# A change to a kernel

A Trainium2 kernel in Tile. Each change is traced through the code before it is run; then its result is given, and at the end why.

## The inputs

From the reference program:

~~~python
D_MODEL = 2048
BATCH = 1
SEQ = 256
DEPTH = 1
DEC_BATCH = 8
DEC_SEQ = 8
PAST_LEN = 2048
PAGE_SIZE = 128
D_MIX = 2 * D_MODEL
D_CONV = D_MIX // 2
D_SSM = D_MIX - D_CONV
CONF_K = 31
SSM_HEAD_DIM = 64
SSM_HEADS = D_SSM // SSM_HEAD_DIM
SSM_GROUPS = 4
SSM_STATE = 128
SSM_CONV_K = 4
SSD_CHUNK = 128
D_XBC = D_SSM + 2 * SSM_GROUPS * SSM_STATE
D_IN = 2 * D_CONV + D_SSM + D_XBC + SSM_HEADS
D_FF = 5632
FFN_CONV_K = 3
N_MOD = 6
EPS = 1e-6
kernel_name = "hymba_conformer_ssd_convffn_adaln_step"
_first_inputs = setup_inputs
_narrow_inputs = setup_inputs
~~~

The reference program's inputs, by name, type and shape:

~~~text
x_prompt: float32 [1, 256, 2048]
x_sample: float32 [8, 8, 2048]
c_prompt: float32 [1, 2048]
c_sample: float32 [8, 2048]
state_conf_conv: float32 [1, 8, 30, 2048]
state_ssm_conv: float32 [1, 8, 3, 3072]
state_ssm: float32 [1, 8, 32, 64, 128]
state_ffn_conv: float32 [1, 8, 2, 11264]
ada_w: float32 [1, 2048, 12288]
ada_b: float32 [1, 12288]
norm_mix_w: float32 [1, 2048]
norm_ffn_w: float32 [1, 2048]
w_in: float32 [1, 2048, 9248]
conf_dw_w: float32 [1, 31, 2048]
conf_dw_b: float32 [1, 2048]
conf_ln_w: float32 [1, 2048]
conf_ln_b: float32 [1, 2048]
ssm_conv_w: float32 [1, 4, 3072]
ssm_conv_b: float32 [1, 3072]
dt_bias: float32 [1, 32]
a_log: float32 [1, 32]
d_skip: float32 [1, 32]
ssm_norm_w: float32 [1, 2048]
w_out: float32 [1, 4096, 2048]
ffn_w_up: float32 [1, 2048, 11264]
ffn_dw_w: float32 [1, 3, 11264]
ffn_dw_b: float32 [1, 11264]
ffn_w_down: float32 [1, 5632, 2048]
final_norm_w: float32 [2048]
~~~

## The kernel

This version passes the check below. Parts that the changes do not touch are left out, as marked.

~~~python
from contextlib import ExitStack
import concourse.bass as bass
import concourse.tile as tile
from concourse import mybir
from concourse._compat import with_exitstack
F32 = mybir.dt.float32
F32R = mybir.dt.float32r
AF = mybir.ActivationFunctionType
ALU = mybir.AluOpType
T = 16
NPR = 256
NT = 320
NB = 8
LS = 8
H = 32
NPAIR = 44
VEC = [
    ("nmw", 16), ("adb", 96), ("nfw", 16), ("fnw", 16), ("cdw", 16 * 31), ("cdb", 16), ("lnw", 16),
    ("lnb", 16), ("scw", 24 * 4), ("scb", 24), ("dsk", 16), ("snw", 16), ("fdw", 88 * 3),
    ("fdb", 88), ("dtb", 32), ("alg", 32),
]
CST = [
    ("qmn", 128), ("one", 128), ("eps", 2), ("idn", 128), ("tri", 128), ("trs", 128),
    ("tr8", 64), ("ts8", 64), ("zm8", 64), ("pd8", 256), ("bms", 8), ("m96", 4), ("st4", 32),
]
def _offsets(table):
    out, o = {}, 0
    for name, w in table:
        out[name] = (o, w)
        o += w
    return out, o
VOFF, VTOT = _offsets(VEC)
COFF, CTOT = _offsets(CST)
V0, C0 = VOFF["nfw"][0], COFF["idn"][0]
SEGS = [(0, 1), (1, 3), (4, 4), (8, 4), (12, 4)]
KPIECE = {1: 8, 3: 2, 4: 2}
NUNIT = {1: 6, 3: 4, 4: 4}
LAST = len(SEGS) - 1
POOLED = (2, 6)
ZLEAD, ZAFTER = 4, (1, 4, 7, 10, 13)
BLOCKS = [(0, 14), (14, 14), (28, 16)]
SKEW = 2
EPS6, EPS5 = 0, 1
SBG, ZLBG, GBG, ZBG, ABG, BBG = 2.6, 5.5, 7.5, 7.5, 5.0, 5.0
GAPS, LNGAPS = (2, 1, 5), (1, 1)
OUT = (1, 2, 3, 4, 4, 2)
class Background:
    def __init__(self):
        self.items = []
        self.step = 0
    def add(self, name, gen):
        self.items.append([name, gen, 0])
    def _advance(self, it):
        try:
            r = next(it[1])
        except StopIteration:
            self.items.remove(it)
            return 0.0
        if isinstance(r, tuple):
            it[2] = self.step + r[1]
            return 0.0
        return r
    def drain(self, budget):
        spent = 0.0
        while spent < budget:
            ready = [it for it in self.items if it[2] <= self.step]
            if not ready:
                return
            spent += self._advance(ready[0])
    def finish(self, *names):
        while True:
            todo = [it for it in self.items if it[0] in names]
            if not todo:
                return
            self._advance(todo[0])
def STEP(k=1):
    return ("step", k)
@with_exitstack
def kernel_body(ctx: ExitStack, tc: tile.TileContext, A: dict):
    nc = tc.nc
    V, S, G, PE, SP = nc.vector, nc.scalar, nc.gpsimd, nc.tensor, nc.sync
    sb = ctx.enter_context(tc.tile_pool(name="sb", bufs=1))
    psp = ctx.enter_context(tc.tile_pool(name="psp", bufs=1, space=bass.MemoryType.PSUM))
    drp = ctx.enter_context(tc.tile_pool(name="drp", bufs=1, space=bass.MemoryType.DRAM))
    def acc_bank(name="acc"):
        return psp.tile([128, 512], F32, tag="acc", name=name, bufs=4)
    def ax_bank(name="ax"):
        return psp.tile([128, 512], F32, tag="ax", name=name, bufs=4)
    def scr(name="scr"):
        return sb.tile([128, 512], F32, tag="scr", name=name, bufs=2)
    cvec = sb.tile([128, VTOT], F32, tag="cvec", name="cvec")
    cst = sb.tile([128, CTOT], F32, tag="cst", name="cst")
    def cv(name, i=0, n=1):
        o, _ = VOFF[name]
        return cvec[:, o + i:o + i + n]
    def cs(name, rows=128, n=None):
        o, w = COFF[name]
        return cst[:rows, o:o + (n or w)]
    def v3(ap, b):
        return ap.rearrange("p (a b) -> p a b", b=b)
    mods = {n: sb.tile([128, T, 9], F32, tag="mod_" + n, name="mod_" + n)
            for n in ("s1", "sh1", "g1", "s2", "sh2", "g2")}
    csil = sb.tile([128, T, 32], F32, tag="csil", name="csil")
    X = [None]
    def new_x():
        X[0] = sb.tile([128, T, NT], F32, tag="X", name="X")
    def load_x(*quarters):
        for q in quarters:
            SP.dma_start(X[0][:, 4 * q:4 * q + 4, :], A["xT"][:, 4 * q:4 * q + 4, :])
    rstd_slot = lambda: sb.tile([128, NT], F32, tag="rstd", name="rstd")
    bg = Background()
    box = {}
    class Stats:
        def __init__(self):
            self.bank = ax_bank("stat")
        def add(self, t, src):
            j = t % 4
            PE.matmul(self.bank[32 * j:32 * j + 32, :NT], cs("one", n=32), src,
                      start=(t < 4), stop=(t >= 12))
        def collect(self):
            self.part = scr("statp")
            S.copy(self.part[:, :NT], self.bank[:, :NT])
        def mean(self, collect=True):
            if collect:
                self.collect()
            part = self.part
            out = ax_bank("mean")
            PE.matmul(out[:, :NT], cs("qmn"), part[:, :NT], start=True, stop=True)
            return out
        def rstd(self, eps, collect=True):
            m = self.mean(collect)
            r = rstd_slot()
            S.activation(r, m[:, :NT], AF.Sqrt, bias=cs("eps", n=2)[:, eps:eps + 1])
            V.reciprocal(r, r)
            return r
    class Sums:
        def __init__(self):
            self.acc = self.first = None
            self.tail = []
        def add(self, t, src):
            if t >= T - 2:
                self.tail.append(src)
            elif self.first is None:
                self.first = src
            elif self.acc is None:
                self.acc = sb.tile([128, NT], F32, tag="sums", name="sums")
                G.tensor_tensor(self.acc, self.first, src, op=ALU.add)
            else:
                G.tensor_tensor(self.acc, self.acc, src, op=ALU.add)
        def total(self):
            out = ax_bank("sum")
            for i, src in enumerate([self.acc] + self.tail):
                PE.matmul(out[:, :NT], cs("one"), src, start=i == 0, stop=i == len(self.tail))
            return out
        def rstd(self, eps):
            m = self.total()
            r = rstd_slot()
            S.activation(r, m[:, :NT], AF.Sqrt, scale=1.0 / 2048.0, bias=cs("eps", n=2)[:, eps:eps + 1])
            V.reciprocal(r, r)
            return r
    def new_quarter(q):
        return (sb.tile([128, 4, NT], F32R, tag=f"HQh{q}", name=f"HQh{q}"),
                sb.tile([128, 4, NT], F32R, tag=f"HQl{q}", name=f"HQl{q}"))
    def modulated(t0, n, rs, scale, shift, tmp, out, parts):
        hi, lo = parts
        o = t0 % 4
        hi, lo = hi[:, o:o + n, :], lo[:, o:o + n, :]
        tmp = tmp[:, 0:n, :]
        for k in range(n):
            out[t0 + k] = (hi[:, k, :], lo[:, k, :])
        xs_ = X[0][:, t0:t0 + n, NPR:NT].rearrange("p t (b i) -> p t b i", b=NB)
        ts_ = tmp[:, :, NPR:NT].rearrange("p t (b i) -> p t b i", b=NB)
        bc = [128, n, NB, LS]
        V.tensor_tensor(ts_, xs_, scale[:, t0:t0 + n, 1:9].unsqueeze(3).to_broadcast(bc), op=ALU.mult)
        V.tensor_tensor(tmp[:, :, NPR:NT], tmp[:, :, NPR:NT],
                        rs[:, NPR:NT].unsqueeze(1).to_broadcast([128, n, 64]), op=ALU.mult)
        V.tensor_tensor(ts_, ts_, shift[:, t0:t0 + n, 1:9].unsqueeze(3).to_broadcast(bc), op=ALU.add)
        S.copy(hi[:, :, NPR:NT], tmp[:, :, NPR:NT])
        for k in range(n):
            V.scalar_tensor_tensor(tmp[:, k, :NPR], X[0][:, t0 + k, :NPR], scale[:, t0 + k, 0:1],
                                   rs[:, :NPR], op0=ALU.mult, op1=ALU.mult)
            S.activation(hi[:, k, :NPR], tmp[:, k, :NPR], AF.Identity, bias=shift[:, t0 + k, 0:1])
            if k % 2 == 1:
                yield 1.5 if k == 1 else 0.8
        V.tensor_tensor(lo[:, :, NPR:NT], tmp[:, :, NPR:NT], hi[:, :, NPR:NT].bitcast(F32),
                        op=ALU.subtract)
        for k in range(n):
            V.scalar_tensor_tensor(lo[:, k, :NPR], tmp[:, k, :NPR], shift[:, t0 + k, 0:1],
                                   hi[:, k, :NPR].bitcast(F32), op0=ALU.add, op1=ALU.subtract)
            if k % 2 == 1:
                yield 1.0
    stream = []
    def entry(**kw):
        stream.append(kw)
    slots = [(None, 0), (None, 1), (None, 2)]
    lent = set()
    dma_next = [0]
    later = []
    def raw_extend(gen, views):
        lent.add(gen)
        slots.extend((gen, v) for v in views)
    def raw_retire(gen):
        lent.discard(gen)
        slots[:] = [v for v in slots if v[0] != gen]
    def pump(limit=None):
        while dma_next[0] < (limit or len(stream)) and slots:
            e = stream[dma_next[0]]
            w = e["w"]
            gen, view = e["slot"] = slots.pop(0)
            if gen is None:
                view = [sb.tile([128, w], F32, tag=f"raw{view}", name=f"raw{view}")]
            dma_next[0] += 1
            n = w // len(view)
            e["raw"] = lambda o, m, view=view, n=n: view[o // n][:, o % n:o % n + m]
            for i in range(0, w, n):
                m = min(n, w - i)
                SP.dma_start(e["raw"](i, m), e["src"][:, i:i + m])
            if e.get("also"):
                e["also"]()
    def release_raw(e):
        if e["slot"][0] is None or e["slot"][0] in lent:
            slots.append(e["slot"])
        pump()
    def split(e, bgq=0.0):
        if "hi" in e:
            return
        w = e["w"]
        e["hi"] = sb.tile([128, w], F32R, tag="whi", name="whi", bufs=2)
        e["lo"] = sb.tile([128, w], F32R, tag="wlo", name="wlo", bufs=2)
        hw = (w // 256) * 128
        r0, r1 = e["raw"](0, hw), e["raw"](hw, w - hw)
        S.copy(e["hi"][:, :hw], r0)
        S.copy(e["hi"][:, hw:], r1)
        E = e.get("lo_on", V)
        if bgq and E is V:
            bg.drain(bgq)
        E.tensor_tensor(e["lo"][:, :hw], r0, e["hi"][:, :hw].bitcast(F32), op=ALU.subtract)
        E.tensor_tensor(e["lo"][:, hw:], r1, e["hi"][:, hw:].bitcast(F32), op=ALU.subtract)
        if bgq and E is G:
            bg.drain(bgq)
        release_raw(e)
    def flush_later():
        for it in list(later):
            later.remove(it)
            it[1]()
    def play(e):
        if "raw" in e and not e.get("done"):
            e["done"] = True
            e["mm"](e["raw"])
            release_raw(e)
            if e.get("post"):
                e["post"]()
    def play_next(n):
        for e in stream[bg.at:dma_next[0]]:
            if n and e["kind"] == "ada" and not e.get("done"):
                play(e)
                n -= 1
    def run_stream():
        pend = []
        pump()
        wpos = [i for i, e in enumerate(stream) if e["kind"] == "w"]
        following = {}
        for a, b in zip(wpos, wpos[1:]):
            following[a] = b
        first = wpos[0]
        for n, e in enumerate(stream):
            bg.at = n
            if e["kind"] == "ada":
                play(e)
                continue
# ... lines 271 to 278 left out
                    it[1]()
            if n == first:
                split(e)
            if e.get("pre"):
                e["pre"]()
            b = e.get("bg", 3.4)
            m = following.get(n)
            if m is not None and "raw" in stream[m]:
                split(stream[m], 0.35 * b)
                bg.drain(0.65 * b)
            else:
                bg.drain(b)
            if "hi" not in e:
                split(e)
            xo = e["x"]() if callable(e["x"]) else e["x"]
            hi, lo = e["hi"], e["lo"]
            banks = []
            if e.get("product"):
                banks.append(e["product"](e["raw"], xo))
                release_raw(e)
            for gi, (bank, ks, first_k, last_k) in enumerate(e["groups"]):
                ps = bank()
                nk = len(ks)
                for ii, k in enumerate(ks):
                    s = (gi * nk + ii) * 128
                    xh, xl = xo[k]
                    st, sp = first_k and ii == 0, last_k and ii == nk - 1
                    PE.matmul(ps[:, :NT], hi[:, s:s + 128], xh, start=st, stop=False)
                    PE.matmul(ps[:, :NT], hi[:, s:s + 128], xl, start=False, stop=False)
                    PE.matmul(ps[:, :NT], lo[:, s:s + 128], xh, start=False, stop=sp)
                banks.append(ps)
                if e.get("each") and gi >= 2 and gi + 2 < len(e["groups"]):
                    e["each"](gi - 2, banks[gi - 2])
            if e.get("each"):
                for i in range(max(0, len(banks) - 4), len(banks)):
                    pend.append(lambda f=e["each"], i=i, b=banks[i]: f(i, b))
            if e.get("evac"):
                pend.append(lambda f=e["evac"], bk=banks: f(bk))
            if m is not None and "hi" not in stream[m] and "raw" in stream[m]:
                split(stream[m])
            if e.get("post"):
                e["post"]()
        for f in pend:
            f()
        flush_later()
    def once(make):
        box = []
        def get():
            if not box:
                box.append(make())
            return box[0]
        return get
    KALL = list(range(T))
    def unit(src, x, evac, **kw):
        entry(kind="w", src=src, w=2048, x=x, evac=lambda bk: evac(bk[0]),
              groups=[(acc_bank, KALL, True, True)], **kw)
    def quarter_units(srcs, x, evac, pre=None, **kw):
        gets = [once(acc_bank) for _ in range(4)]
        for q in range(4):
            entry(kind="w", src=srcs[q], w=2048, x=x,
                  evac=(lambda bk: [evac(i, b) for i, b in enumerate(bk)]) if q == 3 else None,
                  groups=[(gets[i], KALL[4 * q:4 * q + 4], q == 0, q == 3) for i in range(4)],
                  pre=(lambda q=q: pre(q)) if pre else None, **kw)
    def ada_segment_entries(si):
        t0, n = SEGS[si]
        out = []
        get = once(lambda: ax_bank("adaq"))
        kp = KPIECE[n]
        w = 64 * n
        def mm(pc):
            def go(raw):
                ps = get()
                for k2 in range(kp):
                    k = kp * pc + k2
                    for j in range(4):
                        o = (k2 * 4 + j) * w
                        PE.matmul(ps[32 * j:32 * j + 32, :w], csil[:, k, :], raw(o, w),
                                  start=(k == 0), stop=(k == 15))
            return go
        def chain():
            ps = get()
            md = scr("md")
            V.transpose(md[:, :w], ps[:, :w])
            m4 = md[:, :w].rearrange("p (s t r) -> p s t r", s=2, t=n)
            sc, sh = mods["s1"][:, t0:t0 + n, :], mods["sh1"][:, t0:t0 + n, :]
            bc = [128, n, 9]
            V.tensor_tensor(sc, m4[:, 0, :, 0:9], cv("adb", 16 + t0, n).unsqueeze(2).to_broadcast(bc), op=ALU.add)
            V.tensor_tensor(sh, m4[:, 1, :, 0:9], cv("adb", t0, n).unsqueeze(2).to_broadcast(bc), op=ALU.add)
            V.scalar_tensor_tensor(sc, sc, 1.0, cv("nmw", t0, n).unsqueeze(2).to_broadcast(bc),
                                   op0=ALU.add, op1=ALU.mult)
            yield 1.0
            if t0 % 4 == 0:
                box["parts"] = new_quarter(t0 // 4)
            box.setdefault("h", [None] * T)
            yield from modulated(t0, n, box["rstd_x"], mods["s1"], mods["sh1"], box["htmp"], box["h"], box["parts"])
        def post():
            bg.items.insert(0, [f"hq{si}", chain(), 0])
            if si == 0:
                bg.finish("hq0")
        np_ = T // kp
        for pc in range(np_):
            out.append(dict(kind="ada", src=A[f"ads{si}"][pc], w=4 * kp * w, mm=mm(pc), post=post if pc == np_ - 1 else None))
        return out
    def ada_section_entries(i, name, sec):
        out = []
        get = once(lambda: ax_bank("ada2"))
        def mm(k):
            def go(raw):
                ps = get()
                for j in range(4):
                    PE.matmul(ps[32 * j:32 * j + 32, :], csil[:, k, :], raw(512 * j, 512),
                              start=(k == 0), stop=(k == 15))
            return go
        def post():
            def go():
                ps = get()
                md = scr("md")
                V.transpose(md, ps)
                bc = [128, T, 9]
                V.tensor_tensor(mods[name], v3(md[:], 32)[:, :, 0:9],
                                cv("adb", 16 * sec, 16).unsqueeze(2).to_broadcast(bc), op=ALU.add)
                if name == "s2":
                    V.scalar_tensor_tensor(mods[name], mods[name], 1.0,
                                           cv("nfw", 0, 16).unsqueeze(2).to_broadcast(bc),
                                           op0=ALU.add, op1=ALU.mult)
            later.append([1, go])
        for k in range(16):
            out.append(dict(kind="ada", src=A["ada2"][i, k], w=2048, mm=mm(k), post=post if k == 15 else None))
        return out
    def xt_ext(tt):
        return box["extZ"][:, tt, :] if tt < 14 else box["extV"][:, tt - 14, :]
    def ext_views(ext, pad, stride):
        p = ext[:, pad:pad + NPR]
        s = ext[:, pad + NPR:pad + NPR + NB * stride].rearrange("p (b s) -> p b s", s=stride)
        return p, s[:, :, pad:pad + LS], s[:, :, 0:pad]
    def xbc_evac(tb, q):
        def go(i, bank):
            tt = tb + i
            ext = xt_ext(tt)
            p, s, st = ext_views(ext, 3, 11)
            bs = v3(bank[:, NPR:NT], LS)
            if q == 0:
                S.copy(p, bank[:, :NPR])
                S.copy(s, bs)
            else:
                V.tensor_tensor(p, p, bank[:, :NPR], op=ALU.add)
                V.tensor_tensor(s, s, bs, op=ALU.add)
            if q == LAST and i % 2 == 1:
                bg.add("xconv" if tt >= 14 else "xconvz", xbc_conv(tt - 1))
                if tt == 13:
                    SP.dma_start(A["osc"][:, 0:14, :], box["extZ"][:, :, 256:347])
                if tt == 23:
                    SP.dma_start(A["osc"][:, 14:24, :], box["extV"][:, :, 256:347])
        return go
    def xbc_conv(t0):
        if t0 == 0:
            xa = sb.tile([128, 14, 344], F32, tag="X", name="xacc")
            box["xacc"] = xa
            box["BC"] = sb.tile([128, 8, NT], F32, tag="BC", name="BC")
            box["convs"] = set()
        if t0 == 8:
            box["XS"] = sb.tile([128, T, NT], F32, tag="XS", name="XS")
        while t0 >= 12 and t0 - 12 not in box["convs"]:
            yield STEP(1)
        pair = [(tt, xt_ext(tt), box["xacc"][:, tt % 12, :]) for tt in (t0, t0 + 1)]
        for tt, ext, acc in pair:
            S.activation(acc, ext[:, 0:344], AF.Identity, scale=cv("scw", 4 * tt))
        for k in range(1, 4):
            if t0 in POOLED:
                for i, (tt, ext, acc) in enumerate(pair):
                    tap = box["xacc"][:, 12 + i, :]
                    S.activation(tap, ext[:, k:k + 344], AF.Identity, scale=cv("scw", 4 * tt + k))
                    G.tensor_tensor(acc, acc, tap, op=ALU.add)
                yield STEP(1)
                continue
            if k == 1:
                yield STEP(1)
            for tt, ext, acc in pair:
                V.scalar_tensor_tensor(acc, ext[:, k:k + 344], cv("scw", 4 * tt + k), acc,
                                       op0=ALU.mult, op1=ALU.add)
            yield 1.0
        if t0 not in POOLED:
            yield STEP(1)
        for tt, ext, acc in pair:
            dst = box["BC"][:, tt, :] if tt < 8 else box["XS"][:, tt - 8, :]
            S.activation(dst[:, :NPR], acc[:, :NPR], AF.Silu, bias=cv("scb", tt))
            S.activation(v3(dst[:, NPR:NT], LS), ext_sample_out(acc, 259, 11), AF.Silu, bias=cv("scb", tt))
        box["convs"].add(t0)
    def ext_sample_out(acc, start, stride):
        lead = stride - LS
        v = acc[:, start - lead:start - lead + NB * stride].rearrange("p (b s) -> p b s", s=stride)
        return v[:, :, lead:]
    def dt_product(raw, x):
        ps = acc_bank("dtp")
        for k0 in range(0, T, 4):
            if k0 == 12:
                bg.finish(f"hq{LAST}")
            for i in range(2):
                for k in range(k0, k0 + 4):
                    j = 32 * (k % 4)
                    PE.matmul(ps[j:j + 32, :NT], raw(32 * k, 32), x[k][i].bitcast(F32),
                              start=k < 4 and i == 0, stop=k >= 12 and i == 1)
        return ps
    def dt_evac(bank):
        dtr = scr("dtr")
        S.copy(dtr[:, :NT], bank[:, :NT])
        bg.items.insert(0, ["dt", dt_gen(dtr), 0])
    def dt_gen(dtr):
        D = box["D"]
        dtt, dA, acs, de = D["dt"], D["dA"], D["acs"], D["de"]
        yield STEP(1)
        ps = ax_bank("dtT")
        for blk in range(3):
            n = 128 if blk < 2 else 64
            PE.matmul(ps[:n, 32 * blk:32 * blk + 32], dtr[:, 128 * blk:128 * blk + n], cs("st4"), start=True, stop=True)
        G.memset(dtt, 0.0)
        p3 = v3(ps[:, :96], 32)
# ... lines 496 to 500 left out
        S.activation(e, e, AF.Exp, scale=-1.0)
        S.activation(D["ea"], cv("alg", 0, 32), AF.Exp)
        yield 0.5
        V.tensor_scalar(s, e, 2.0, None, op0=ALU.add)
        V.reciprocal(s, s)
        G.tensor_tensor(s, s, e, op=ALU.mult)
        G.tensor_tensor(s2, s, s, op=ALU.mult)
# ... lines 508 to 512 left out
        G.tensor_scalar(p, p, 1.0, 2.0, op0=ALU.add, op1=ALU.mult)
        G.tensor_tensor(p, p, s, op=ALU.mult)
        G.tensor_scalar(dtt, dtt, 0.0, None, op0=ALU.max)
        G.tensor_tensor(dtt, p, dtt, op=ALU.add)
        G.tensor_scalar(D["ea"], D["ea"], -1.0, None, op0=ALU.mult)
        G.tensor_tensor(dA, dtt, D["ea"].unsqueeze(1).to_broadcast([128, 3, 32]), op=ALU.mult)
        dam = sp[:, 0:256]
        G.tensor_tensor(v3(dam[:64], 32), dA[:64, 2, :].unsqueeze(1).to_broadcast([64, NB, 32]),
                        cs("bms", 64).unsqueeze(2).to_broadcast([64, NB, 32]), op=ALU.mult)
        yield STEP(1)
        yield STEP(2)
        ps = ax_bank("acs")
# ... lines 525 to 529 left out
        o, _ = COFF["pd8"]
# ... lines 531 to 544 left out
        ps = ax_bank("acsh")
# ... lines 546 to 552 left out
    def cblk(p):
        return box["cblk"][p % 2]
    def glu_pre(p):
        def go():
            SP.dma_start(box["cst8"][p % 2], A["cse"][p])
        return go
    def gate_evac(p):
        def go(bank):
            S.activation(box["V"][:, p, :], bank[:, :NT], AF.Sigmoid)
        return go
    def val_evac(p):
        def go(bank):
            u, st = box["cu"], box["cst8"][p % 2]
            sg = box["V"][:, p, :]
            V.tensor_tensor(u[:, 30:286], bank[:, :NPR], sg[:, :NPR], op=ALU.mult)
            V.tensor_tensor(v3(st, 38)[:, :, 30:38], v3(bank[:, NPR:NT], LS), v3(sg[:, NPR:NT], LS), op=ALU.mult)
            later.append([1, lambda: conv_begin(p)])
        return go
    def conv_begin(p):
        if p > 1:
            bg.finish(f"cconv{p - 2}")
        u, blk = box["cu"], cblk(p)
        win = bass.AP(tensor=u.tensor, offset=u.offset, ap=[u.ap[0], [LS, 32], [1, 38]])
        S.copy(blk[:, 0:32, :], win)
        flat = blk.rearrange("p b w -> p (b w)")
        S.copy(flat[:, 1216:1520], box["cst8"][p % 2])
        later.append([1, lambda: SP.dma_start(A["oconf"][p], flat[:, 1186:1520])])
        bg.add(f"cconv{p}", conf_conv(p, blk))
    def conf_conv(p, blk):
# ... lines 582 to 588 left out
        V.tensor_scalar(v3(b, LS), tap(1), w(1), None, op0=ALU.mult)
# ... lines 590 to 594 left out
        V.tensor_tensor(v, v, a, op=ALU.add)
        yield STEP(1)
        box["statv"].add(p, v)
        if p == T - 1:
            rt = sb.tile([128, 3104], F32, tag="RT", name="lnt")
# ... lines 600 to 602 left out
    def ln_gen():
# ... lines 604 to 609 left out
        st = Stats()
        sq = box["lnsq"]
        for q in range(4):
            v = Vt[:, 4 * q:4 * q + 4, :]
            E = V if q % 2 == 0 else G
# ... lines 615 to 626 left out
        for q in range(4):
            v = Vt[:, 4 * q:4 * q + 4, :]
            E = V if q % 2 == 0 else G
# ... lines 630 to 634 left out
    def z_evac(t):
        def go(bank):
            zs = scr("z")[:, :NT]
            S.copy(zs, bank[:, :NT])
            S.dma_start(box["zd"][:, t, :], zs)
        return go
    def acsb_load(dst, h0, nh, t0, n, rows):
        SP.dma_start(dst, box["acsd"][h0:h0 + nh, t0:t0 + n].unsqueeze(0).to_broadcast([rows, nh, n]))
    def ssd_prompt():
        bg.finish("xconvz", "xconv")
        R = sb.tile([128, 5120], F32, tag="X", name="ssdx")
        D, XS, BC = box["D"], box["XS"], box["BC"]
        hT = R[:, 0:2048]
        xdt = [R[:, 2048 + 512 * i:2560 + 512 * i] for i in range(2)]
        U = [v3(R[:, 3072 + 512 * i:3584 + 512 * i], 128) for i in range(2)]
# ... lines 650 to 653 left out
        def load(i):
            c, g, hh = items[i]
            acsb_load(U[i % 2], 8 * g + 4 * hh, 4, 128 * c, 128, 128)
# ... lines 657 to 709 left out
        def state(n):
            c, g = divmod(n, 4)
            ps = ax_bank("sps")
            PE.matmul(ps, bcs[n % 2][:, 0:128], xdt[n % 2], start=True, stop=True)
            hg = hT[:, 512 * g:512 * g + 512]
            if c == 0:
                S.copy(hg, ps)
            else:
                V.tensor_tensor(hg, hg, ps, op=ALU.add)
# ... lines 719 to 738 left out
    def ssd_sample_in():
        R = sb.tile([128, 5120], F32, tag="X", name="ssdq")
        D, XS, BC = box["D"], box["XS"], box["BC"]
# ... lines 742 to 747 left out
        ps = ax_bank("Btp")
# ... lines 749 to 752 left out
        ps = ax_bank("cbp")
# ... lines 754 to 804 left out
        V.tensor_tensor(xst[o], xd[r], xst[r].bitcast(F32), op=ALU.subtract)
# ... lines 806 to 813 left out
    def ssd_sample():
        D, XS, BC = box["D"], box["XS"], box["BC"]
        cpad = box["RT"][:, 2048:3072].rearrange("p (f g q w) -> p f g q w", f=2, g=4, q=4)
        RV = box["RV"] = sb.tile([128, 5120], F32, tag="RV", name="ssdv")
        hb = [RV[:, 0:2048], RV[:, 2048:4096], box["hb2"]]
        xd, yo = RV[:64, 4096:4608], RV[:, 4608:5120]
        def h0_load(i):
            if i < 8:
                SP.dma_start(hb[i % 3], A["h0"][4 * (i % 2) + i // 2])
# ... lines 823 to 826 left out
        st = box["statg"] = Sums()
        yield STEP(2)
        def add_in(g, hf):
            ps2 = ax_bank("yot")
            for k in range(4):
                PE.transpose(ps2[:, 128 * k:128 * k + 128], yo[:, 128 * k:128 * k + 128], cs("idn"))
            t0 = NPR + 32 * hf
            dst = XS[:, 4 * g:4 * g + 4, t0:t0 + 32].rearrange("p t (q i) -> p t q i", i=8)
            src = ps2[:, :].rearrange("p (t q w) -> p t q w", t=4, q=4)[:, :, :, 0:8]
            V.tensor_tensor(dst, dst, src, op=ALU.add)
        def finish_piece(g, hf):
            add_in(g, hf)
            yield 0.3
            yield from gate_part(g, NPR * hf, NPR + 64 * hf)
        def sums():
            if box["sums"]:
                q, sq = box["sums"]
                for k in range(4):
                    st.add(4 * q + k, sq[:, k, :])
                box["sums"] = None
                z_load(q + 2)
# ... lines 848 to 867 left out
    def z_load(q):
        if q < 4:
            SP.dma_start(box["zq"][q % 2], box["zd"][:, 4 * q:4 * q + 4, :])
    def gate_part(q, a, b):
        w = b - a
        t4 = slice(4 * q, 4 * q + 4)
        zq = box["zq"][q % 2]
        y, z = box["XS"][:, t4, a:b], zq[:, :, a:b]
        if a == 0:
            S.activation(zq, zq, AF.Silu)
        V.tensor_tensor(y, y, z, op=ALU.mult)
        if a:
            S.activation(zq, box["XS"][:, t4, :], AF.Square)
            box["sums"] = (q, zq)
        yield 1.2 if w > 64 else 0.4
    def b_split():
        bg.finish("ssd")
        box["b"] = []
        for q in range(4):
            hi, lo = new_quarter(q)
            for k in range(4):
                t = 4 * q + k
                y, w = box["XS"][:, t, :], cv("snw", t)
                S.activation(hi[:, k, :], y, AF.Copy, scale=w)
                V.scalar_tensor_tensor(lo[:, k, :], y, w, hi[:, k, :].bitcast(F32), op0=ALU.mult, op1=ALU.subtract)
                box["b"].append((hi[:, k, :], lo[:, k, :]))
    def x_update(t, bank, g, st=None):
        V.scalar_tensor_tensor(X[0][:, t, :NPR], bank[:, :NPR], mods[g][:, t, 0:1], X[0][:, t, :NPR],
                               op0=ALU.mult, op1=ALU.add)
        u = sb.tile([128, 64], F32, tag="u64", name="u64", bufs=2)
        V.tensor_tensor(v3(u[:], LS), v3(bank[:, NPR:NT], LS),
                        mods[g][:, t, 1:9].unsqueeze(2).to_broadcast([128, NB, LS]), op=ALU.mult)
        V.tensor_tensor(X[0][:, t, NPR:NT], X[0][:, t, NPR:NT], u, op=ALU.add)
        if st is not None:
            x_square(t, box[st])
            S.activation(X[0][:, t, :], X[0][:, t, :], AF.Copy, scale=cv("fnw", t))
    def x_square(t, stats):
        q = box["sqv"][t % len(box["sqv"])]
        S.activation(q, X[0][:, t, :], AF.Square)
        stats.add(t, q)
    def b_update(t, bank):
        r, u, g = box["rsg"], box["uv"][t % 4], mods["g1"]
        V.scalar_tensor_tensor(u[:, :NPR], bank[:, :NPR], g[:, t, 0:1], r[:, :NPR], op0=ALU.mult, op1=ALU.mult)
        V.tensor_tensor(v3(u[:, NPR:NT], LS), v3(bank[:, NPR:NT], LS),
                        g[:, t, 1:9].unsqueeze(2).to_broadcast([128, NB, LS]), op=ALU.mult)
        V.tensor_tensor(u[:, NPR:NT], u[:, NPR:NT], r[:, NPR:NT], op=ALU.mult)
        (G if t < T - 2 else V).tensor_tensor(X[0][:, t, :], X[0][:, t, :], u, op=ALU.add)
        x_square(t, box["stat2"])
    def fviews(i):
        return box["fext"][:, i, :], box["facc"][:, i, :]
    def up_evac(p, half):
        def go(bank):
            i = 2 * (p % 2) + half
            n = p + NPAIR * (1 - half)
            ext, acc = fviews(i)
            pr, s, st = ext_views(ext, 2, 10)
            if p < 2:
                G.memset(ext[:, 0:2], 0.0)
            G.tensor_copy(st, box["fst"][:, n])
            S.copy(pr, bank[:, :NPR])
            S.copy(s, v3(bank[:, NPR:NT], LS))
            if half == 1:
                bg.items.insert(0, [f"act{p}", act_gen(p), 0])
        return go
    def act_gen(p):
        sg, act = box["fsg"][:, p % 2, :], box["fact"]
        accs = []
        for half in range(2):
            n = p + NPAIR * (1 - half)
            ext, acc = fviews(2 * (p % 2) + half)
            S.activation(acc, ext[:, 0:336], AF.Identity, scale=cv("fdw", 3 * n))
            G.tensor_copy(box["nfs"][:, n, 0, :], ext[:, 256:258])
            G.tensor_copy(box["nfs"][:, n, 1:9, :], ext[:, 258:338].rearrange("p (b s) -> p b s", s=10)[:, :, 8:10])
            accs.append((n, ext, acc))
        for k in (1, 2):
            for n, ext, acc in accs:
                V.scalar_tensor_tensor(acc, ext[:, k:k + 336], cv("fdw", 3 * n + k), acc, op0=ALU.mult, op1=ALU.add)
            yield 1.0
        ng, _, ga = accs[0]
        nv, _, va = accs[1]
        S.activation(sg[:, :NPR], ga[:, :NPR], AF.Silu, bias=cv("fdb", ng))
        S.activation(v3(sg[:, NPR:NT], LS), ext_sample_out(ga, 258, 10), AF.Silu, bias=cv("fdb", ng))
        V.scalar_tensor_tensor(act[:, :NPR], va[:, :NPR], cv("fdb", nv), sg[:, :NPR], op0=ALU.add, op1=ALU.mult)
        V.scalar_tensor_tensor(v3(act[:, NPR:NT], LS), ext_sample_out(va, 258, 10), cv("fdb", nv),
                               v3(sg[:, NPR:NT], LS), op0=ALU.add, op1=ALU.mult)
        s = p % 16
        S.copy(box["ah"][:, s, :], act)
        V.tensor_tensor(box["al"][:, s, :], act, box["ah"][:, s, :].bitcast(F32), op=ALU.subtract)
        yield 1.2
    with tc.manual_schedule():
        cin = sb.tile([128, T, 32], F32, tag="scr", name="cin", bufs=2)
# ... lines 959 to 962 left out
        W0 = sb.tile([128, 3072], F32, tag="RT", name="rt0")
        box["htmp"] = W0[:, 0:1280].rearrange("p (t n) -> p t n", n=NT)
        box["spt"] = W0[:, 1280:1280 + 384]
        sst = W0[:, 1664:1664 + 576]
        zx = sb.tile([128, 14, 347], F32, tag="Z", name="extZ")
        rv = sb.tile([128, 5120], F32, tag="RV", name="rv0")
        vx = rv[:, 0:3470].rearrange("p (t n) -> p t n", n=347)
        box["extZ"], box["extV"] = zx, vx
        rx = sb.tile([128, 5, 1024], F32, tag="XS", name="rx")
        rb = sb.tile([128, 2048], F32, tag="BC", name="rb")
        raw_extend("xs", [[rx[:, 2 * i, :], rx[:, 2 * i + 1, :]] for i in range(2)] + [[rx[:, 4, :], rv[:, 3470:4494]]])
        raw_extend("bc", [[rb]])
        D = {}
        for n, shape in (("dt", [128, 3, 32]), ("dA", [128, 3, 32]), ("acs", [128, 3, 32]), ("de", [128, 3, 32]),
                         ("ea", [128, 32]), ("decp", [128, 32]), ("eap", [128, 2, 32]), ("decs", [128, 256])):
            D[n] = sb.tile(shape, F32, tag="D" + n, name="D" + n)
        box["D"] = D
        box["acsd"] = drp.tile([32, NT], F32, tag="acsd", name="acsd")
        box["zd"] = drp.tile([128, T, NT], F32, tag="zd", name="zd")
        S.activation(csil, cin, AF.Silu)
        aq = [ada_segment_entries(i) for i in range(len(SEGS))]
        st = Stats()
        for q, tag in enumerate(("HQh2", "HQl2", "HQh3", "HQl3")):
            sq = sb.tile([128, 4, NT], F32, tag=tag, name="sq" + tag)
            S.activation(sq, X[0][:, 4 * q:4 * q + 4, :], AF.Square)
            for k in range(4):
                st.add(4 * q + k, sq[:, k, :])
        box["rstd_x"] = st.rstd(EPS6)
        for q in (2, 3):
            parts = [sb.tile([128, 1024], F32, tag=f"HQ{c}{q}", name=f"r{c}{q}") for c in "hl"]
            raw_extend(f"q{q}", [parts])
        aq0 = aq[0]
        ada2 = []
        for i, (name, sec) in enumerate((("g1", 2), ("sh2", 3), ("s2", 4), ("g2", 5))):
            ada2.append(ada_section_entries(i, name, sec))
        fill = ada2[0] + ada2[1] + ada2[2]
        def fill_one():
            if fill:
                stream.append(fill.pop(0))
        stream.extend(aq0)
        hget = lambda: box["h"]
        NX = 24
        orders = ["WAAWAAWAAAWA", "WAAAAWWAAWAAWW", "AWAAWAAWAAWAWW", "AWAAWAAWAAWAWW", "WWWWWW"]
        W1 = A["w1"]
        for si, (t0, n) in enumerate(SEGS):
            nxt = list(aq[si + 1]) if si + 1 < len(SEGS) else []
            g = 0
            nt = NUNIT[n]
            for ch in orders[si]:
                if ch == "A":
                    stream.append(nxt.pop(0))
                    continue
                if (si, g) == (LAST, 0):
                    entry(kind="w", src=A["wdt"], w=512, x=hget, product=dt_product, hi=None, lo=None, groups=[],
                          evac=lambda bk: dt_evac(bk[0]), bg=SBG)
                ev = xbc_evac(nt * g, si)
                def pre(si=si, g=g, t0=t0, n=n):
                    if g == 0:
                        bg.finish(f"hq{si}")
                        if t0 + n in (8, 12):
                            raw_retire(f"q{(t0 + n) // 4}")
                    if (si, g) == (LAST, 0):
                        raw_retire("bc")
                    if (si, g) == (LAST, 1):
                        raw_retire("xs")
                    if (si, g) == (LAST, 0):
                        pads()
                entry(kind="w", src=A[f"wxs{si}"][g], w=128 * n * nt, x=hget,
                      each=ev, groups=[(acc_bank, list(range(t0, t0 + n)), True, True) for _ in range(nt)],
                      bg=SBG, pre=pre)
                g += 1
            assert g * nt == NX and not nxt
        def late_loads():
            SP.dma_start(cvec[:, V0:], A["cvec"][:, V0:])
            SP.dma_start(cst[:, C0:], A["cst"][:, C0:])
            SP.dma_start(sst, A["sst"])
        def pads():
            for ext, a, b in ((zx, 0, 14), (vx, 14, 24)):
                G.memset(ext[:, :, 0:3], 0.0)
                pad = ext[:, :, 259:347].rearrange("p t (b s) -> p t b s", s=11)[:, :, :, 0:3]
                G.tensor_copy(pad, sst[:, 24 * a:24 * b].rearrange("p (t b s) -> p t b s", b=NB, s=3))
        stream[40]["also"] = late_loads
        def glu_begin():
            bg.finish("dt", "xconvz", "xconv")
            bg.add("ssdp", ssd_prompt())
            zt = sb.tile([128, 5120], F32, tag="Z", name="zraw")
            raw_extend("z", [[zt[:, 2048 * i:2048 * i + 2048]] for i in range(2)])
            rt = sb.tile([128, 3104], F32, tag="RT", name="rt1")
            box["cblk"] = [rt[:, 1520 * i:1520 * i + 1520].rearrange("p (b w) -> p b w", w=38) for i in range(2)]
            box["cst8"] = [zt[:, 4096 + 304 * i:4400 + 304 * i] for i in range(2)]
            box["cu"] = zt[:, 4704:4990]
            G.memset(box["cu"][:, 0:30], 0.0)
            box["V"] = sb.tile([128, T, NT], F32, tag="RV", name="Vt")
        def z_unit(t, zbg=GBG):
            def pre():
                if t == T - 4:
                    raw_retire("z")
            unit(W1[32 + t], hget, z_evac(t), pre=pre, bg=zbg, **({} if t < ZLEAD else dict(lo_on=G)))
            fill_one()
        nz = 0
        for _ in range(ZLEAD):
            z_unit(nz, ZLBG)
            nz += 1
        for p in range(T):
            def pre(p=p):
                if p == 0:
                    glu_begin()
                glu_pre(p)()
# ... lines 1071 to 1074 left out
            if p in ZAFTER:
                z_unit(nz)
                nz += 1
        while nz < T:
            z_unit(nz, ZBG)
            nz += 1
        while fill:
            fill_one()
        def a_pre(q):
# ... lines 1084 to 1088 left out
            if q == 0:
                bg.finish("ssdp", *[f"cconv{p}" for p in range(T)], "ln")
                box["a"] = [None] * T
                for qq in range(4):
                    hi, lo = new_quarter(qq)
                    S.copy(hi, box["V"][:, 4 * qq:4 * qq + 4, :])
                    V.tensor_tensor(lo, box["V"][:, 4 * qq:4 * qq + 4, :], hi[:, :, :].bitcast(F32), op=ALU.subtract)
                    for k in range(4):
                        box["a"][4 * qq + k] = (hi[:, k, :], lo[:, k, :])
                bg.finish("ssdq")
                RT = sb.tile([128, 3104], F32, tag="RT", name="ssds")
                box["RT"] = RT
                box["xdts"] = RT[:64, 0:2048]
                S.copy(RT[:64, 0:2048], box["xdts0"])
                cpad = RT[:, 2048:3072].rearrange("p (f g q w) -> p f g q w", f=2, g=4, q=4)
                G.memset(RT[:, 2048:3072], 0.0)
                for f in range(2):
                    for g in range(4):
                        G.tensor_copy(cpad[:, f, g, :, 0:8],
                                      v3(box["BC"][:, 4 + g, NPR + 32 * f:NPR + 32 * f + 32], LS))
                stb = box["stb"] = sb.tile([128, 2560], F32R, tag="BC", name="stb")
                bsF, Bt = stb[:, 0:1024].rearrange("p (f n) -> p f n", f=2), box["Bts0"]
                for f in range(2):
                    r = slice(32 * f, 32 * f + 32)
                    S.copy(bsF[0:32, f, :], Bt[r])
                    S.copy(bsF[32:64, f, :], Bt[r])
                    V.tensor_tensor(bsF[64:96, f, :], Bt[r], bsF[r, f, :].bitcast(F32), op=ALU.subtract)
                zt = sb.tile([128, 5120], F32, tag="Z", name="zt")
# ... lines 1117 to 1120 left out
        WO = A["wo"]
# ... lines 1122 to 1124 left out
        def b_pre(q):
            if q == 0:
                sq = sb.tile([128, 4, NT], F32, tag="XS", name="sq")
                box["sqv"] = [sq[:, i, :] for i in range(4)]
                box["uv"] = [box["RT"][:, NT * i:NT * i + NT] for i in range(4)]
                box["last_sums"]()
            if q == 1:
                box["rsg"] = box["statg"].rstd(EPS6)
                box["stat2"] = Sums()
                for tag, size in (("RV", 5120), ("Z", 5120), ("BC", 2560)):
                    views = sb.tile([128, size], F32, tag=tag, name="raw" + tag)
                    raw_extend("b", [[views[:, 2048 * i:2048 * i + 2048]] for i in range(size // 2048)])
# ... lines 1137 to 1144 left out
        def h2_quarter(qq, r):
            yield from modulated(4 * qq, 4, r, mods["s2"], mods["sh2"], box["htmp"], box["h2"], new_quarter(qq))
        def f_pre(q):
            if q == 0:
                flush_later()
                ft = sb.tile([128, 5120], F32, tag="XS", name="ft")
# ... lines 1151 to 1153 left out
                rt = sb.tile([128, 3072], F32, tag="RT", name="rt2")
# ... lines 1155 to 1160 left out
                def meanwhile(n):
                    for _ in range(n):
                        play(todo.pop(0))
# ... lines 1164 to 1170 left out
            if q == 3:
                box["nfs"] = sb.tile([128, 88, 9, 2], F32, tag="BC", name="nfs")
                box["ah"] = sb.tile([128, 16, NT], F32R, tag="RV", name="ah")
                box["al"] = sb.tile([128, 16, NT], F32R, tag="Z", name="al")
# ... lines 1175 to 1177 left out
        def first_pairs(i, b):
            up_evac(i // 2, i % 2)(b)
        at = len(stream) + 1
        quarter_units([A["wuq"][q] for q in range(4)], h2get, first_pairs, pre=f_pre)
        stream[at:at] = between
        def up_pair(p):
            unit(A["wu"][NPAIR + p], h2get, up_evac(p, 0))
            fill_one()
            unit(A["wu"][p], h2get, up_evac(p, 1))
            fill_one()
# ... lines 1188 to 1191 left out
            def pre(kmax):
                def go():
                    bg.finish(*[f"act{p}" for p in range(kmax + 1)])
                    if last and "stat3" not in box:
                        box["stat3"] = Sums()
                        box["sqv"] = [box["rt2"][:, 2048:2368], box["rt2"][:, 2368:2688]]
                return go
# ... lines 1199 to 1232 left out
def _pack_cst():
# ... lines 1234 to 1236 left out
    def put(name, a):
        o, _ = COFF[name]
        out[:a.shape[0], o:o + a.shape[1]] = a
# ... lines 1240 to 1248 left out
    same = (i[:, None] // 8) == (i[None, :] // 8)
# ... lines 1250 to 1260 left out
    put("eps", np.tile(np.array([[1e-6, 1e-5]], np.float32), (128, 1)))
# ... lines 1262 to 1276 left out
    for i, (t0, n) in enumerate(SEGS):
# ... lines 1278 to 1282 left out
    def tiles(w, n):
        return w.reshape(w.shape[0], 128, n, 128).transpose(2, 1, 0, 3)
    def quarters(w, n):
        a = w.reshape(4, 4, 128, n // 4, 4, 128)
        return a.transpose(3, 0, 2, 4, 1, 5).reshape(n // 4, 4, 128, 2048)
    xbc = win[:, :, 6144:9216]
    xbc = np.concatenate([xbc[:, :, 2048:], xbc[:, :, :2048]], 2)
    for i, (t0, n) in enumerate(SEGS):
# ... lines 1291 to 1306 left out
    def ch(a):
        a = a.reshape(a.shape[:-1] + (-1, 128))
        return np.moveaxis(np.moveaxis(a, -1, 0), -1, 1)
# ... lines 1310 to 1331 left out
_OUT = {"oy": (128, 16, 320), "oconf": (16, 128, 334), "osc": (128, 24, 91), "ossm": (9, 128, 2048), "offn": (128, 1584)}
def kernel(**inputs):
# ... lines 1334 to 1342 left out
    for name, a in ins.items():
        arrays[f"in_{name}_dram"] = a
        aps[name] = nc.dram_tensor(f"in_{name}_dram", a.shape, _mybir.dt.from_np(a.dtype), kind="ExternalInput").ap()
    for name, shape in _OUT.items():
        aps[name] = nc.dram_tensor(f"out_{name}_dram", shape, F32, kind="ExternalOutput").ap()
# ... lines 1348 to 1365 left out
~~~

## The check

Each version is built for the chip and then run in the instruction-level simulator with its race detector on. The run must end, and the outputs must be finite and agree with the reference within bounds. A version can fail by a data race, a semaphore race, a deadlock, NaN or inf, wrong values, a read of memory that it has not written, or a refusal by the build. The simulator fills memory that was never written with NaN and refuses most reads of bytes that still belong to an earlier tile. Tile gives a tile its slot at its first write; tiles of one tag take their slots in the order in which the code first writes them, while other ready work may be reordered; a deadlock over slots is found when the kernel is built. The race detector takes semaphore waits and drains, with what follows from them, as order. Queue order serves between TensorE's matmuls and transposes, except in the row-tile case below; on another engine it does not order a compute instruction's write after an earlier compute instruction's read, whatever the distance. It also counts as data races, when nothing orders them, two engines on one PSUM bank and 32-partition quadrant, reads included; two matmuls from different row tiles of one tiling mode into one bank and quadrant; and two Pool instructions in which different Q7 cores both read or both write the same 16 partitions, the cores being counted from each operand's start partition. A wait on an engine's compute instruction covers its earlier compute instructions. Most reads of SBUF or PSUM bytes last written under another tensor's name are refused, padding included.

## Change 1, to the kernel above

~~~diff
--- before.py
+++ after.py
@@ -32,10 +32,11 @@
 VOFF, VTOT = _offsets(VEC)
 COFF, CTOT = _offsets(CST)
 V0, C0 = VOFF["nfw"][0], COFF["idn"][0]
-SEGS = [(0, 1), (1, 3), (4, 4), (8, 4), (12, 4)]
-KPIECE = {1: 8, 3: 2, 4: 2}
-NUNIT = {1: 6, 3: 4, 4: 4}
+SEGS = [(0, 1), (1, 2), (3, 4), (7, 5), (12, 4)]
+KPIECE = {1: 8, 2: 4, 4: 2, 5: 1}
+NUNIT = {1: 6, 2: 6, 4: 4, 5: 3}
 LAST = len(SEGS) - 1
+LATE = 42
 POOLED = (2, 6)
 ZLEAD, ZAFTER = 4, (1, 4, 7, 10, 13)
 BLOCKS = [(0, 14), (14, 14), (28, 16)]
@@ -133,6 +134,10 @@
             S.activation(r, m[:, :NT], AF.Sqrt, bias=cs("eps", n=2)[:, eps:eps + 1])
             V.reciprocal(r, r)
             return r
+    def busy(n):
+        ps = ax_bank("busy")
+        for _ in range(n):
+            PE.matmul(ps[:, :256], cs("one"), csil[:, 0:8, :].rearrange("p a b -> p (a b)"), start=True, stop=True)
     class Sums:
         def __init__(self):
             self.acc = self.first = None
@@ -221,16 +226,22 @@
         if e["slot"][0] is None or e["slot"][0] in lent:
             slots.append(e["slot"])
         pump()
-    def split(e, bgq=0.0):
-        if "hi" in e:
-            return
+    def split_hi(e):
         w = e["w"]
         e["hi"] = sb.tile([128, w], F32R, tag="whi", name="whi", bufs=2)
         e["lo"] = sb.tile([128, w], F32R, tag="wlo", name="wlo", bufs=2)
-        hw = (w // 256) * 128
+        hw = w // 2
+        S.copy(e["hi"][:, :hw], e["raw"](0, hw))
+        S.copy(e["hi"][:, hw:], e["raw"](hw, w - hw))
+    def split(e, bgq=0.0):
+        if "lo_done" in e or e.get("product"):
+            return
+        w = e["w"]
+        hw = w // 2
         r0, r1 = e["raw"](0, hw), e["raw"](hw, w - hw)
-        S.copy(e["hi"][:, :hw], r0)
-        S.copy(e["hi"][:, hw:], r1)
+        if "hi" not in e:
+            split_hi(e)
+        e["lo_done"] = True
         E = e.get("lo_on", V)
         if bgq and E is V:
             bg.drain(bgq)
@@ -288,8 +299,7 @@
                 bg.drain(0.65 * b)
             else:
                 bg.drain(b)
-            if "hi" not in e:
-                split(e)
+            split(e)
             xo = e["x"]() if callable(e["x"]) else e["x"]
             hi, lo = e["hi"], e["lo"]
             banks = []
@@ -314,7 +324,7 @@
                     pend.append(lambda f=e["each"], i=i, b=banks[i]: f(i, b))
             if e.get("evac"):
                 pend.append(lambda f=e["evac"], bk=banks: f(bk))
-            if m is not None and "hi" not in stream[m] and "raw" in stream[m]:
+            if m is not None and "raw" in stream[m]:
                 split(stream[m])
             if e.get("post"):
                 e["post"]()
@@ -367,14 +377,20 @@
             V.scalar_tensor_tensor(sc, sc, 1.0, cv("nmw", t0, n).unsqueeze(2).to_broadcast(bc),
                                    op0=ALU.add, op1=ALU.mult)
             yield 1.0
-            if t0 % 4 == 0:
-                box["parts"] = new_quarter(t0 // 4)
             box.setdefault("h", [None] * T)
-            yield from modulated(t0, n, box["rstd_x"], mods["s1"], mods["sh1"], box["htmp"], box["h"], box["parts"])
+            a = t0
+            while a < t0 + n:
+                b = min(t0 + n, a // 4 * 4 + 4)
+                if a % 4 == 0:
+                    box["parts"] = new_quarter(a // 4)
+                yield from modulated(a, b - a, box["rstd_x"], mods["s1"], mods["sh1"], box["htmp"], box["h"], box["parts"])
+                a = b
         def post():
             bg.items.insert(0, [f"hq{si}", chain(), 0])
             if si == 0:
+                split_hi(next(e for e in stream if e["kind"] == "w"))
                 bg.finish("hq0")
+                busy(5)
         np_ = T // kp
         for pc in range(np_):
             out.append(dict(kind="ada", src=A[f"ads{si}"][pc], w=4 * kp * w, mm=mm(pc), post=post if pc == np_ - 1 else None))
@@ -416,13 +432,15 @@
             tt = tb + i
             ext = xt_ext(tt)
             p, s, st = ext_views(ext, 3, 11)
-            bs = v3(bank[:, NPR:NT], LS)
+            run = ext[:, 27:347]
             if q == 0:
-                S.copy(p, bank[:, :NPR])
-                S.copy(s, bs)
+                (S.copy if i % 2 == 0 else V.tensor_copy)(run, bank[:, :NT])
+            elif q < LAST:
+                V.tensor_tensor(run, run, bank[:, :NT], op=ALU.add)
             else:
-                V.tensor_tensor(p, p, bank[:, :NPR], op=ALU.add)
-                V.tensor_tensor(s, s, bs, op=ALU.add)
+                V.tensor_tensor(p, run[:, :NPR], bank[:, :NPR], op=ALU.add)
+                V.tensor_tensor(s, v3(run[:, NPR:NT], LS), v3(bank[:, NPR:NT], LS), op=ALU.add)
+                G.tensor_copy(st, v3(sst[:, 24 * tt:24 * tt + 24], 3))
             if q == LAST and i % 2 == 1:
                 bg.add("xconv" if tt >= 14 else "xconvz", xbc_conv(tt - 1))
                 if tt == 13:
@@ -981,6 +999,7 @@
         box["zd"] = drp.tile([128, T, NT], F32, tag="zd", name="zd")
         S.activation(csil, cin, AF.Silu)
         aq = [ada_segment_entries(i) for i in range(len(SEGS))]
+        busy(6)
         st = Stats()
         for q, tag in enumerate(("HQh2", "HQl2", "HQh3", "HQl3")):
             sq = sb.tile([128, 4, NT], F32, tag=tag, name="sq" + tag)
@@ -1002,7 +1021,7 @@
         stream.extend(aq0)
         hget = lambda: box["h"]
         NX = 24
-        orders = ["WAAWAAWAAAWA", "WAAAAWWAAWAAWW", "AWAAWAAWAAWAWW", "AWAAWAAWAAWAWW", "WWWWWW"]
+        orders = ["WAWAWAAW", "AWAAWAAWAAAW", "AAWAAAWAAAWAAAWAAAWAAW", "AWAWAWAWAWAWAWAW", "WWWWWW"]
         W1 = A["w1"]
         for si, (t0, n) in enumerate(SEGS):
             nxt = list(aq[si + 1]) if si + 1 < len(SEGS) else []
@@ -1019,11 +1038,11 @@
                 def pre(si=si, g=g, t0=t0, n=n):
                     if g == 0:
                         bg.finish(f"hq{si}")
-                        if t0 + n in (8, 12):
-                            raw_retire(f"q{(t0 + n) // 4}")
-                    if (si, g) == (LAST, 0):
+                        if si in (2, 3):
+                            raw_retire(f"q{si}")
+                    if (si, g) == (LAST - 1, 3):
                         raw_retire("bc")
-                    if (si, g) == (LAST, 1):
+                    if (si, g) == (LAST - 1, 6):
                         raw_retire("xs")
                     if (si, g) == (LAST, 0):
                         pads()
@@ -1039,9 +1058,7 @@
         def pads():
             for ext, a, b in ((zx, 0, 14), (vx, 14, 24)):
                 G.memset(ext[:, :, 0:3], 0.0)
-                pad = ext[:, :, 259:347].rearrange("p t (b s) -> p t b s", s=11)[:, :, :, 0:3]
-                G.tensor_copy(pad, sst[:, 24 * a:24 * b].rearrange("p (t b s) -> p t b s", b=NB, s=3))
-        stream[40]["also"] = late_loads
+        stream[LATE]["also"] = late_loads
         def glu_begin():
             bg.finish("dt", "xconvz", "xconv")
             bg.add("ssdp", ssd_prompt())
~~~

### Trace

1. Hunks in order.
 - Constants: SEGS becomes (0,1),(1,2),(3,4),(7,5),(12,4); KPIECE and NUNIT gain keys 2 and 5; LATE=42.
 - `busy(n)`: one tile of tag "ax", n matmuls into columns 0:256.
 - `split` is divided into `split_hi` and a lo part guarded by "lo_done"; `hw = w // 2`; product entries are skipped.
 - `run_stream` calls `split` unconditionally at two places.
 - `chain` walks a segment in quarter pieces; post calls `split_hi` and `busy(5)`.
 - `xbc_evac` stores 320 contiguous columns at ext[27:347], and unpacks at LAST with a G copy of the state.
 - `busy(6)` before Stats; new orders; raw_retire moved; `pads` loses the state copy; late_loads moves to stream[42].

2. Segment sums: 1+2+4+5+4 = 16. Units: NUNIT 6,6,4,3,4 give 4,4,6,8,6 W entries. Orders: "WAWAWAAW" has 4 W and 4 A; segment 1 has kp=4, so 4 pieces. "AWAAWAAWAAAW": W 4, A 8; segment 2 kp=2 gives 8 pieces. "AAWAAAWAAAWAAAWAAAWAAW": W 6, A 2+3+3+3+3+2=16; segment 3 kp=1 gives 16. "AWAWAWAWAWAWAWAW": 8 W, 8 A; segment 4 gives 8. Last 6 W. The assertion `g * nt == NX and not nxt` holds.

3. Widths. W entries: 128·n·nt = 768, 1536, 2048, 1920, 2048. Ada widths 4·kp·64·n: si0 2048; si1 4·4·128=2048; si2 2048; si3 4·1·320=1280; si4 2048. All fit 2048. The host packing loops over SEGS in _layout, with the loop bodies in lines left out; whether they follow KPIECE and NUNIT is not printed.

4. Raw views. For "xs" and "q" slots, a view has two pieces, n = w//2, and `raw(o,m)` returns `view[o // n][:, o % n:o % n + m]`. Is any request crossing pieces? split with hw = w//2: r0 = raw(0,w/2), r1 = raw(w/2,w/2); both exact. The old (w//256)*128 for w=1920 would be 896, crossing; the new 960 is right. The rest of the split is elementwise, so 960 not being a multiple of 128 is harmless. For ada si3: w_ = 320, raw(o,320) with o = 0,320,640,960; n=640: pieces 0..639 and 640..1279; no crossing. si1: w_=128, fine. wdt product: raw(32k,32), n=256; fine. Each raw piece is 1024 wide, enough for 1024.

5. Bank and transpose for si3: the accumulator is ps[32j:32j+32,:320], in one 512-column bank. md[:, :320] viewed s=2,t=5,r=32: 2·5·32 = 320. Four col tiles at 0,32,64,96 use different quadrants. `m4[:,0,:,0:9]` is [128,5,9]; fine. `v.transpose` on 320 columns is ten 32-blocks.

6. chain quarters. si=1: t0=1,n=2: a=1,b=3, one piece of 2, parts of quarter 0. si=2: t0=3,n=4: a=3,b=4 n=1; then a=4,b=7 n=3, new_quarter(1). si=3: t0=7,n=5: a=7,b=8 n=1; a=8,b=12 n=4 with new_quarter(2). si=4: quarter 3. htmp holds 1280/320 = 4 tiles; enough. In `modulated` n=3: out[t0+k]; loops are per k; o=t0%4=0. n=1 at 7: o=3, 3:4. Fine.

7. Does quarter 2's slot get freed in time? new_quarter(2) is tags HQh2/HQl2, previously raw slot "q2". The chain of hq3 writes it. `raw_retire(f"q{si}")` for si in (2,3) fires in pre of (2,0) and (3,0). post of si=3's ada inserts hq3 into bg, while segment 2's W units run, after (2,0). The retirement of q2 removes it from free slots, but an entry already pumped into q2 would still hold raw data there. Any such entry was pumped before (2,0)'s pre. At most seven-odd slots run ahead; hq3's chain starts after the 16th A of segment 2's order, 20 positions later than the segment's first W. Entries are processed in order, so by then all those pumped before (2,0) have been played. However split can be later than play: following-W splits occur one ahead only. Reads precede in program order. For si=4 (quarter 3), q3 retired at (3,0), chain hq4 starts after the 8th A of segment 3, position 14 of that order. Slots at that time: 3 raw + 3 xs + 1 bc + q2/q3. Pumped ahead ≤9 entries; A 8 at offset 14, pre(3,0) at offset 1. 13 positions exceed the number in flight (at most 8 once q2 is gone). Closed.

8. bc retired at (3,3), xs at (3,6). A next writer of BC is xbc_conv(0), added when q==LAST, i odd, in W (4,0). Order 3 positions: W at 1,3,5,7,...; (3,3) at offset 7; the end is at 16, then the wdt entry and (4,0). Entries in flight at (3,3): up to 7, offsets 7..14; consumed before (4,0)'s each. XS is written from t0==8, later, with xs retired at offset 13: up to 6 in flight, offsets 13–15, wdt, (4,0), (4,1). xconv t0=8 writes "XS" after tt=9 is evacuated, in (4,2). (4,1)'s raw is split before (4,1) runs. Earlier W split reads precede in program order. And xbc_conv(14)'s extV: the xs slot also uses rv[:,3470:4494], beyond vx's 3470 columns. Fine.

9. Column 27:347 versus the layout. ext is 347 wide; p = 3:259, s starts at 259+11b+3. run sample b sits at 27+256+8b = 283+8b. At LAST: p = run[:, :256] + bank, output ext[3:259], input ext[27:283]. In-place overlap with shift 24, two tensor inputs with one from PSUM, so fp32 `tensor_tensor` has 1× only, ascending; output at i writes below input index by 24 and reads go ahead of writes. Port-halving applies to single-source 2×_2P and 4×_2P only. Correct direction.
 Does p's write reach 259? Run samples start at 283, untouched. Then s: output 262+11b+i, input 283+8b+i. Is a write landing on unread input? Element e=8b+i, output 262+11b+i, input 283+8b+i; the difference input−output = 21−3b: b=0 21, b=7 0. Output at b equals input of e' with 8b'+i' = 11b+i−21 = e+3b−21 ≤ e. So every input overwritten is already read or is the same element. Ascending is safe.
 Then st: 259+11b+0..2, written by G after s; depends on s's input reads (WAR, tracked by Tile). Its values come from sst cols 24tt+3b+s, `v3(...,3)` is [128,8,3]; st is [128,8,3]. Good.

10. The simulator: does an overlapping in-place operand pass? An instruction-level simulator normally reads the whole operand before writing; either way the values are right. Whether the build refuses overlapping in-place tensor_tensor, the Trainium skill says only the compiler back end's validity check rejects overlaps where 2×_2P/4× could engage, which this is not.

11. Uninitialized reads: ext[0:3] is memset by pads in pre of (4,0); the pad is written at LAST; conv reads 0:347 after. Does pads' G.memset collide with run? Columns 0:3 versus 27:347; no. sst is loaded by `late_loads` at stream[42], first read at (4,0). sst is RT's 1664:2240; spt is 1280:1664; no overlap. Stream length: 2 aq0 + 8 + 12 + 22 = 44, so index 42 is in segment 2's order, an existing entry when indexed. cvec[V0:] carries nfw onward, i.e. scw, dtb; chain uses nmw and adb, before V0. cst[C0:] is idn onward; first use is at dt. scw first used at (4,0). The pump for entry 42 precedes segment 3. Closed. `osc` reads columns 256:347: at tt=13, i odd, q==LAST, after tt's state copies, p's tail and s. All written: 256:259 by p, the rest by s and st. Yet G's copy for tt 12 was in the loop. Good.

12. sst is a name in kernel_body bound after xbc_evac is defined but before it runs; a closure. Does RT stay under that name until the last state copy at tt=23? glu_begin allocates "rt1" in pre of p==0, after ZLEAD z units, but the (4,5) `each` may be pending. Each entries push the last four into pend, run in lines left out, but glu_begin first does `bg.finish("dt","xconvz","xconv")`, which already needed pend to be drained. Order holds.

13. busy: tag "ax" with bufs=4; bank never read. csil[:,0:8,:] as 256 columns, moving F32, cs("one") F32: F32 matmul is legal. Is `csil` written by then? `busy(6)` follows S.activation(csil). Is cst "one" loaded then? C0 starts at idn, after qmn, one, eps, so it is in the early load (left out lines 959–962; Stats reads it next). A tile that is written and never read still gets a release after its accessors. In post of si 0, busy(5) runs after hq0's finish; the "adaq" bank for segment 1 is written at later mm. ax order: busy, stat, mean, adaq0, busy, adaq1... four slots rotating, each predecessor released. Deadlock question: adaq1 in slot 1 after stat; fine. Same columns rewritten by start=True matmuls is queue ordered.

14. split_hi in post: `next(e for e in stream if kind w)` is the first W; is "raw" present? post is run by play of stream[1], after release_raw and its pump; W is stream[2], with three raw slots and more, so pumped at the first pump(). whi/wlo: "lo" tile is allocated without a write; slot at first write. Later split at n==first does the lo part. hi and lo tags are separate, so no order trouble.
 For the wdt entry: hi=None, lo=None, product true: split returns early both before and after. In old code "hi" in e returned. `m` for wdt: `split(stream[m])` then returns; release_raw once in product path. Good.
 Double call: lo_done stops a second release_raw. After split, "raw" remains, so the repeated post-matmul call returns at lo_done. ok.

15. When does LAST evacuate vs. first_evac: q==0 writes run with S (even i) or V.tensor_copy (odd); PSUM source, SBUF destination, legal. Bank tile indexes nt·g+i up to 23. With nt differing per segment, all 24 tiles covered. acc tag, 4 buffers: six groups of nt=6; `each` at gi≥2 with gi+2<6: gi=2,3 evacuate 0,1; remaining i from max(0,6-4)=2..5 pend. Group 4 needs slot of 0, evacuated at gi=2: before group 4's write. Group 5 needs bank 1, evacuated at gi=3. Good. nt=3: gi=2, 4<3 false; pend 0..2. Good: old NUNIT had 6 and 4.
 nk for n=5: s=(gi·5+ii)·128, with s+128 up to 1920; fine.

16. dt_product: `bg.finish(hq4)` at k0==12; x uses box["h"] filled to 12 by then. xo for segment 3 uses 7..11 after hq3. Good. wdt entry placed before (4,0) in the stream reads csil nothing. Its `bg.finish` covers the chain.

17. The riskiest new access is the overlapped unpack at LAST, closed by difference 21−3b ≥ 0, with the state copy written after. The unprinted host packing is the residue. The forecast is a pass.

Verdict before the run: it passes the check (chance of passing: 77 in 100).

### Result

The version passed the check. It also gave the right result on a Trainium2 chip.

## Why change 1 passed

A near version deadlocked:

~~~text
DeadlockException: Deadlock detected!
Tile BC_2069 (needed by I-2338, InstActivation from kernel.py::482) is waiting for a slot of tag 'BC' (without tag= or offset=, a tile's tag is its name) of pool 'sb' (bufs=1); all of that tag's slots are held by rb_86.
If the tiles on a line above must be live at the same time, raise bufs= for their tag or give some of them another tag.
  line 1365, in kernel: with _tile.TileContext(nc) as tc:
~~~

From that version to this one:

~~~diff
--- before.py
+++ after.py
@@ -1041,7 +1041,7 @@
                         if si in (2, 3):
                             raw_retire(f"q{si}")
-                    if (si, g) == (LAST, 0):
+                    if (si, g) == (LAST - 1, 3):
                         raw_retire("bc")
-                    if (si, g) == (LAST, 1):
+                    if (si, g) == (LAST - 1, 6):
                         raw_retire("xs")
                     if (si, g) == (LAST, 0):
~~~

The riskiest place is where the borrowed raw slots go back. `rb` is tag "BC" with bufs=1, and the `rx` views are tag "XS". `xbc_conv(0)` makes the tile "BC" and first writes it in its final activation, after the first `each` pair of unit (4,0).

In the near version "bc" was retired only in the pre of (LAST, 0). With (4,0) already split, up to 7 slots could hold entries from (4,1) onward. One of these sat in `rb`, and the deadlock shows that its read comes after the BC write in code order. So BC needs rb's slot, and rb's release needs a later read. The message names exactly this: BC_2069 needed by an InstActivation, with the slot held by rb_86. Tile finds it at build, so nothing of that version reached a chip.

The first half of the rule is in the check's own terms, and the message applies it: a tile takes its slot at its first write. Here `with tc.manual_schedule():` keeps each engine's instructions in the order written, so the old holder must be finished in code order.

Here `if (si, g) == (LAST - 1, 3):` retires "bc" at offset 7 of "AWAWAWAWAWAWAWAW". The 7 slots then reach offsets 8 to 14 at most, all consumed before `wdt` and (4,0). `(LAST - 1, 6)` is offset 13. Six slots reach at most (4,2), whose raw is split during (4,1), before `xbc_conv(8)` exists. The deadlock message covers only BC; the XS half is not run on its own.

The trace in hindsight. The forecast was right, and step 8 decided it, naming both retirements and the first writers of BC and XS.

Step 8 miscounts: "up to 7, offsets 7..14" lists eight; (3,3) is already split, so 8 to 14. "offsets 13–15, wdt, (4,0), (4,1)" should be 14, 15, wdt, (4,0), (4,1), (4,2). Its conclusion survives.

Step 1 says that `run_stream` calls `split` unconditionally at two places. Only `split(e)` is unconditional; the call after the matmuls keeps `if m is not None and "raw" in stream[m]:`.

Step 7: "At most seven-odd slots run ahead" is 3+3+1+2 = 9 at (2,0). "20 positions later than the segment's first W" is 18, offset 20 against offset 2.

Steps 3 and 12 rested on left-out lines. The pass settles the host packing for these widths and the order before `glu_begin`.

To carry over. When a raw-load slot borrowed from a later tile's bufs=1 tag is retired, count the entries that may still hold it at that point and check that each is read before the new tile's first write; recount when the order strings or piece counts change.
